# A change to a kernel

A Trainium2 kernel in raw Bass. Each change is traced through the code before it is run; then its result is given, and at the end why.

## The inputs

From the reference program:

~~~python
D_MODEL = 1024
BATCH = 1
SEQ = 512
DEPTH = 1
PLE_DIM = 256
HEAD_DIM = 64
D_CONF = 3 * D_MODEL // 8
D_SHORT = 3 * D_MODEL // 8
D_POOL = D_MODEL - D_CONF - D_SHORT
D_IN = 2 * D_CONF + 3 * D_SHORT + D_POOL
IN_SPLITS = tuple(int(v) for v in np.cumsum([D_CONF, D_CONF, D_SHORT, D_SHORT, D_SHORT]))
CONF_KERNEL = 31
SHORT_KERNEL = 3
POOL_WINDOWS = (2, 4, 8, 16)
N_POOL_GROUPS = len(POOL_WINDOWS)
POOL_GROUP = D_POOL // N_POOL_GROUPS
N_EXPERTS = 32
TOP_K = 4
D_EXPERT = D_MODEL
SWIGLU_LIMIT = 7.0
SWIGLU_ALPHA = 1.702
MOE_BLOCK = 128
LN_EPS = 1e-5
DEEPNORM_ALPHA = float((2 * DEPTH) ** 0.25)
DEEPNORM_BETA = float((8 * DEPTH) ** -0.25)
ATTN_WIDTH = D_MODEL // 2
ATTN_HEADS = 8
ATTN_HEAD_DIM = ATTN_WIDTH // ATTN_HEADS
DILATED_PAIRS = ((128, 1), (512, 4), (2048, 16))
ATTN_BLOCK = 128
ROPE_THETA = 10000.0
HGRN_WIDTH = D_MODEL - ATTN_WIDTH
HGRN_EXPAND = 128
HGRN_HEADS = HGRN_WIDTH // HGRN_EXPAND
HGRN_CHUNK = 16
NORM_EPS = 1e-6
def setup_inputs(seed=0):
    out = dict(first_inputs(seed))
    for name, value in second_inputs(seed + 1).items():
        if name != "x":
            out[name + "_2"] = value
    return out
def setup_inputs(seed=0):
    import zlib
    import numpy as np
    out = dict(_drawn_inputs(seed))
    spreads = {}
    factors = {'conv_a_b': 2.698,
     'ln_a_b': 3.908,
     'router_b': 2.71,
     'b_gate_up': 7.932,
     'b_down': 5.238,
     'norm1_w_2': 4.296,
     'hgrn_norm_w_2': 6.846,
     'norm2_w_2': 13.47,
     'final_norm_w_2': 7.444}
    for name, (base, spread) in spreads.items():
        noise = np.random.default_rng([zlib.crc32(name.encode()), seed]).standard_normal(out[name].shape)
        drawn = base * np.exp(spread * noise) if base else spread * noise
        out[name] = __import__('jax').numpy.asarray(drawn.astype(out[name].dtype))
    for name, factor in factors.items():
        out[name] = (out[name] * factor).astype(out[name].dtype)
    return out
~~~

## The kernel

This version passes the check below. Parts that the changes do not touch are left out, as marked.

~~~python
from contextlib import ExitStack
import numpy as np
import concourse.bass as bass
from concourse import mybir
ALU = mybir.AluOpType
ACT = mybir.ActivationFunctionType
AX = mybir.AxisListType
F32 = mybir.dt.float32
F32R = mybir.dt.float32r
I32 = mybir.dt.int32
U32 = mybir.dt.uint32
P = 128
S = 512
D = 1024
KT = D // P
TT = S // P
C_CONF = 384
NC_T = C_CONF // P
D_POOL = 256
CONV_A = 31
CONV_B = 3
POOL_PAD = 16
E = 32
TOPK = 4
ALPHA = float(2 ** 0.25)
LN_EPS = 1e-5
NORM_EPS = 1e-6
LIMIT = 7.0
SW_ALPHA = 1.702
TOP_GATE = float(LIMIT / (1.0 + np.exp(-SW_ALPHA * LIMIT)))
CAP = 96
BLOCKS = (S * TOPK + E * (CAP - 1)) // CAP
TABLE = BLOCKS + 2
LEAST_BLOCKS = -(-S * TOPK // CAP)
MAX_PER_EXPERT = -(-S // CAP)
META = 64
NB_META = 56
META_T = META - 1
META_LAST = META - 2
CHUNKS = 2
GU_PIECES = 8
PIECES = 12
ORDER = [0, 1, 10, 11, 2, 3, 4, 5, 6, 7, 8, 9]
PLACE = [ORDER.index(i) for i in range(PIECES)]
PAIRS = 4
HEADS = 8
DH = 64
SCALE = DH ** -0.5
HG_HEADS = 4
LEVELS = 9
AHEAD = 4
TILE_LEVELS = 7
O_AT = [17, 20, 23, 26]
FFN = 2816
FFN_T = FFN // P
NEG = -1.0e30
RING = 6
CH = 4096
HW = CH // 2
PRE = 10
PRE_SLOT = [0, 1, 2, 3, 4, 5, 3, 4, 5, 3]
RING2 = 3
POST = 9
FFN_HALVES = FFN_T + FFN_T // 2
FRAW = 3
FPAIRS = 3
PAR = {}
# ... lines 68 to 74 left out
N_PAR = _at
class Steps:
    def __init__(self, eng, sem, base=0):
        self.eng, self.sem, self.base, self.n = eng, sem, base, 0
    def __call__(self, ins):
        self.mark(ins)
        self.wait()
    def mark(self, ins):
        ins.then_inc(self.sem, 1)
        self.n += 1
    def wait(self):
        self.eng.wait_ge(self.sem, self.base + self.n)
def build(nc, a):
    ctx = ExitStack()
    with ctx:
        def sb(name, shape, dt=F32):
            return ctx.enter_context(nc.sbuf_tensor(name, shape, dt))
        def sem(name):
            return ctx.enter_context(nc.semaphore(name))
        parts = [CH, CH, CH, CH, 2 * CH]
        with ExitStack() as alias:
            ring_r = [alias.enter_context(nc.sbuf_tensor(f"ring_r{n}", [P, w], F32R)) for n, w in enumerate(parts)]
            room_r = alias.enter_context(nc.sbuf_tensor("room_r", [P, 24576], F32R))
# ... lines 98 to 109 left out
        small = sb("small", [P, 128])
        bank = [ctx.enter_context(nc.psum_tensor(f"bank{i}", [P, 512], F32)) for i in range(8)]
        def v(at, n):
            return room[:, at:at + n]
        def vr(at, n):
            return room_r[:, at:at + n]
        def ring_at(at, n, of=None):
            q = min(at // CH, 4)
            return (ring if of is None else of)[q][:, at - q * CH:at - q * CH + n]
        def slot(n):
            return ring_at(n * CH, CH)
        def pcol(name, n=0):
            return par[:, PAR[name] + n:PAR[name] + n + 1]
        eps_ln, eps_rms = pcol("eps", 0), pcol("eps", 1)
        ident = cst[:, 0:P]
        ones = cst[:, P:2 * P]
        before = cst[:, 2 * P:3 * P]
        xT = v(0, KT * S).rearrange("p (k t) -> p k t", k=KT)
        z = v(4096, 17 * S).rearrange("p (j t) -> p j t", j=17)
        UP = 544
        upad = v(12800, NC_T * UP).rearrange("p (i t) -> p i t", i=NC_T)
        cpad = v(14432, NC_T * 516).rearrange("p (i t) -> p i t", i=NC_T)
        PP = S + POOL_PAD
# ... lines 133 to 137 left out
        AV, AG, CG, BV, BG, PL = [0, 2, 4], [1, 3, 5], [6, 8, 10], [7, 9, 11], [14, 15, 16], [12, 13]
# ... lines 139 to 146 left out
        GT = v(9216, S)
# ... lines 148 to 169 left out
        w_lo = [ring_at(n * HW, HW, ring_r) for n in range(PIECES)]
        w_hi = [vr(at, HW) for at in (20480, 22528, 14336, 9216)]
        idx_tok = sb("idx_tok", [P, 1], U32)
        idx_row = sb("idx_row", [P, 1], U32)
# ... lines 174 to 200 left out
        AT = ring_at(4 * CH, 2 * CH).rearrange("p (h j t) -> p h j t", h=HG_HEADS, j=TT)
        c2 = slot(3)
        madd, cosT, sinT = (c2[:, n * S:(n + 1) * S] for n in range(1, 4))
        lmask = c2[:, 4 * S:4 * S + 8 * P].bitcast(I32).rearrange("p (l s) -> p l s", l=8)
        v_tok = v(10240, TT * S).rearrange("p (j c) -> p j c", j=TT)
        i_tok = v(12288, TT * S).rearrange("p (j c) -> p j c", j=TT)
        mix_att = rowvec[:, :].rearrange("p (m t) -> p m t", m=4)
        mix_hg = v(0, HG_HEADS * S).rearrange("p (m t) -> p m t", m=HG_HEADS)
        mixed = [mix_att[:, m, :] for m in range(4)] + [mix_hg[:, m, :] for m in range(HG_HEADS)]
        on = c2[:, 2 * S:6 * S].rearrange("p (j c) -> p j c", j=TT)
        junk = c2[:, 6 * S:7 * S]
        hms = small[:, 64:64 + TT * HG_HEADS]
        QB = [0, P, 3 * P, 6 * P]
        sc = [v(14336 + QB[i], (i + 1) * P) for i in range(TT)]
        ex = [v(20480 + QB[i], (i + 1) * P) for i in range(TT)]
        PB = [0, 4 * P, 8 * P, 7 * P]
        pTa = v(8192, 10 * P)
        probs = [pTa[:, PB[j]:PB[j] + S - j * P] for j in range(TT)]
        un2 = ring_at(4 * CH, CH).rearrange("p (i d) -> p i d", i=TT)
        u2T_hi = vr(0, KT * S).rearrange("p (k t) -> p k t", k=KT)
        u2T_lo = vr(20480, KT * S).rearrange("p (k t) -> p k t", k=KT)
        fraw_w = [ring_at(n * HW, HW) for n in (0, 1, 6)]
        fpair = [ring_at(n * CH, CH, ring_r) for n in (5, 1, 2)]
        f_hi = [q[:, 0:HW] for q in fpair]
        f_lo = [q[:, HW:CH] for q in fpair]
        kt_hi, kt_lo = (ring_at(at, 4 * S, ring_r).rearrange("p (k t) -> p k t", k=4) for at in (4 * CH, 4 * CH + HW))
        fact = v(4096, FFN_T * S).rearrange("p (f t) -> p f t", f=FFN_T)
        fsig = v(15360, 2 * S).rearrange("p (a t) -> p a t", a=2)
        outt = hn
        h_dram = nc.dram_tensor("h_rows", (S, D), F32).ap()
        sum_dram = nc.dram_tensor("sum_rows", (S + CAP, D), F32).ap()
        slot_dram = nc.dram_tensor("slot_rows", (TABLE * CAP, 4), U32).ap()
        names = """xT_in consts_in xtok_in start_in ln1_rows_in late_in table_zeroed h_out scattered y_out z_ready z_evac
# ... lines 234 to 239 left out
            un_ready unT_ready uT_done_a uT_done_v p_ready p_evac hsig_ready rot_done fK_ready lv_ready lv_upd
            lv_copied asum_ready p_evac_v vt_ready vt_evac o_ready o_evac ostd_ready on_ready oT_ready
            hmix_ready sc_ready sc_done e2_ready pn_ready pt_ready pt_evac pv_ready pv_evac o2_ready h3_ready
            un3_ready unT3_ready u2T_hi u2T_lo f_ready fs_ready f_evac fhi_done flo_done kt_hi kt_lo fd_ready h4_ready
            out_ready out_written pool_waited dve_steps pool_steps moe_dve lb_ready
# ... lines 245 to 252 left out
        post_used = ([("p_ready", 4 * (c + 1)) for c in range(5)] + [("vt_ready", 4), ("vt_ready", 8)]
                     + [("o2_ready", 7), ("o2_ready", 8)])
        assert len(pre_used) == PRE and len(post_used) == POST
        def chunk_cols(n):
            return {4: KT * P, 9: 2 * D}.get(n, CH)
        def chunk(eng, n):
            q = PRE_SLOT[n]
            eng.wait_ge(chunk_in[q], 16 * PRE_SLOT[0:n + 1].count(q))
            return slot(q)
        def after(b, s):
            return b * PIECES + (s + 1)
        def landed(eng, b, s):
            i = ORDER[s]
            eng.wait_ge(raw_in[i], b * 16 if i >= 10 else b * 16 + 16)
        def counted(edge, s):
            return 3 if edge and s in (1, 2) else 1
        def chunk2(eng, n):
            q = n % RING2
            eng.wait_ge(chunk_in[q], 16 * (PRE_SLOT.count(q) + n // RING2 + 1))
            return slot(n % RING2)
        def xt_bank(b, q):
            return bank[6 + q] if isinstance(b, int) and b == 0 else bank[q]
        def ffn_used(f):
            return 2 * f + 2 if f < FFN_T else 2 * FFN_T + (f - FFN_T) + 1
        block = ctx.enter_context(nc.Block())
        @block.sync
        def _(sp):
# ... lines 280 to 294 left out
            T = sp.value_load(meta[0:1, META_T:META_T + 1], min_val=LEAST_BLOCKS, max_val=BLOCKS)
            last = sp.value_load(meta[0:1, META_LAST:META_LAST + 1], min_val=LEAST_BLOCKS - 1, max_val=BLOCKS - 1)
            def block_loads(b, first):
                expert = sp.value_load(meta[0:1, bass.ts(b, 1)], min_val=0, max_val=E - 1)
                for i in range(PIECES):
                    if not first:
                        sp.wait_ge(s["used"], after(b, PLACE[i]) if i >= 10 else after(b - 1, PLACE[i]))
                    elif i == 6:
                        sp.wait_ge(s["plep_ready"], 2 * TT)
                    elif i == 10:
                        sp.wait_ge(s["pleg_ready"], 2 * TT)
                    sp.dma_start(raw_w[i], a["wmoe"][bass.ts(expert, 1), i].rearrange("o p n -> (o p) n"))\
                      .then_inc(raw_in[i], 16)
# ... lines 308 to 327 left out
            for f in range(FFN_HALVES):
                if f == 0:
                    sp.wait_ge(s["vt_ready"], 8)
                elif f == 2:
                    sp.wait_ge(s["sc_done"], HEADS * TT)
                    sp.wait_ge(s["oT_ready"], TT)
                elif f >= FRAW:
# ... lines 335 to 344 left out
        def _(pool):
# ... lines 346 to 377 left out
            T = pool.value_load(meta[0:1, META_T:META_T + 1], min_val=LEAST_BLOCKS, max_val=BLOCKS)
            def wait_counted(name, value):
                pool.wait_ge(s[name], value)
                pool.sem_inc(s["pool_waited"], 1)
            def gather(b):
                pool.tensor_copy(idx_tok[0:CAP, :], places[0:CAP, bass.ds(b, 1), 1]).then_inc(s["tok_kept"], 1)
                wait_counted("tok_kept", b + 1)
                pool.indirect_dma_start(xg[0:CAP, :], None, h_dram,
                                        bass.IndirectOffsetOnAxis(ap=idx_tok[0:CAP, :], axis=0))\
                    .then_inc(s["rows_in"], 16)
            def select(b):
                pool.tensor_copy(sel_cur, sel_all[:, bass.ds(b, 1)].broadcast_to([P, CAP])).then_inc(s["sel_ready"], 1)
            def keep_rows(b):
                pool.tensor_copy(idx_row[0:CAP, :], places[0:CAP, bass.ds(b, 1), 0]).then_inc(s["idx_kept"], 1)
                pool.tensor_copy(gate_cur[0:CAP, :], places[0:CAP, bass.ds(b, 1), 2].bitcast(F32)).then_inc(s["idx_kept"], 1)
            def rows_out(b):
                wait_counted("y_copied", b * 2 + 2)
                wait_counted("idx_kept", b * 2 + 2)
                pool.indirect_dma_start(sum_dram, bass.IndirectOffsetOnAxis(ap=idx_row[0:CAP, :], axis=0),
                                        y_sb[0:CAP, :], None, bounds_check=S + CAP - 1, compute_op=ALU.add)\
                    .then_inc(s["y_out"], 16)
            def block_pool(b, first):
                wait_counted("rows_in", b * 16 + 16)
                wait_counted("xt_ready", b + 1)
                gather(b + 1)
                if not first:
                    rows_out(b - 1)
                    wait_counted("y_out", b * 16)
                keep_rows(b)
                wait_counted("used", after(b, PLACE[4]))
                select(b + 1)
# ... lines 409 to 422 left out
        def _(act):
# ... lines 424 to 432 left out
            for j in range(17):
# ... lines 434 to 444 left out
                act.wait_ge(s["z_ready"], j + 1)
                act.activation(dst, bank[j % 4][:, :], ACT.Sigmoid if j in AG else ACT.Copy).then_inc(s["z_evac"], 1)
                if j == 8:
                    act.dma_start(hn, a["xtok"].rearrange("p (i d) -> p i d", i=TT)).then_inc(s["xtok_in"], 16)
# ... lines 449 to 486 left out
            def gathered_hi(b):
                act.wait_ge(s["xt_ready"], b + 1)
                for q in range(2):
                    ins = act.activation(xT_hi[:, 4 * q:4 * q + 4, 0:CAP],
                                         xt_bank(b, q)[:, 0:4 * CAP].rearrange("p (k s) -> p k s", k=4), ACT.Copy)
                ins.then_inc(s["x_hi"], 1)
            def ple_gate(g):
                act.wait_ge(s["pleg_ready"], g + 1)
                if g >= 4:
                    act.wait_ge(s["ple_evac"], g - 3)
                act.activation(sgate[g % 4], bank[1 + g % 2][:, :], ACT.Sigmoid)
                act.wait_ge(s["plep_ready"], g + 1)
                act.activation(pproj[g % 4], bank[3 + g % 2][:, :], ACT.Copy).then_inc(s["ple_parts"], 1)
            act.wait_ge(s["h_ready"], 2 * TT)
            act.wait_ge(s["hnT_ready"], KT)
            for g in range(2 * TT):
# ... lines 503 to 505 left out
                if g == 4:
                    act.wait_ge(s["gT_ready"], 1)
                    act.activation(GT[0:E, :], bank[6][0:E, :], ACT.Copy).then_inc(s["GT_ready"], 1)
                if g == 1:
                    act.wait_ge(s["bias_one"], 1)
                    act.activation(bias_tab, braw, ACT.Copy).then_inc(s["bias_hi"], 1)
            act.wait_ge(s["meta_ready"], 3)
            T = act.value_load(meta[0:1, META_T:META_T + 1], min_val=LEAST_BLOCKS, max_val=BLOCKS)
            def sigmoids(b, c):
                act.wait_ge(s["gate_done"], b * CHUNKS + (c + 1))
                act.activation(sig_sb[0:CAP, :], bank[2 * c][0:CAP, :], ACT.Sigmoid, scale=SW_ALPHA)\
                   .then_inc(s["sig_done"], 1)
            def turned_hi(b, c):
                act.wait_ge(s["turned"], b * CHUNKS + (c + 1))
                act.activation(actT_hi[:, 4 * c:4 * c + 4, 0:CAP],
                               bank[4 + c][:, 0:4 * CAP].rearrange("p (k s) -> p k s", k=4), ACT.Copy)\
                   .then_inc(s["act_hi"], 1)
            def outputs(b):
                act.wait_ge(s["used"], after(b + 1, 3))
                act.wait_ge(s["idx_kept"], b * 2 + 2)
                for n in range(2):
                    act.activation(y_sb[0:CAP, n * 512:(n + 1) * 512], bank[6 + n][0:CAP, :], ACT.Copy,
                                   scale=gate_cur[0:CAP, :]).then_inc(s["y_copied"], 1)
            def first_chunk(b, first=False):
                sigmoids(b, 0)
                split_hi(b, 9, first)
                split_hi(b, 10, first)
                turned_hi(b, 0)
                split_hi(b, 11, first)
# ... lines 535 to 540 left out
            with act.Fori(1, BLOCKS + 1) as b:
                with act.If(b <= T):
# ... lines 543 to 554 left out
                    with act.If(b == T):
                        sigmoids(b - 1, 1)
                        split_hi(b, 2, last=True)
                        turned_hi(b - 1, 1)
                        split_hi(b, 3)
# ... lines 560 to 568 left out
            for k in range(0, KT, 2):
                act.wait_ge(s["unT_ready"], k + 1)
                act.activation(uT[:, k, :], bank[k][:, :], ACT.Copy, scale=pcol("norm1", k)).then_inc(s["uT_done_a"], 1)
            act.wait_ge(s["lb_ready"], 1)
            act.activation(small[:, 0:2 * HG_HEADS], small[:, 0:2 * HG_HEADS], ACT.Exp).then_inc(s["lbe_ready"], 1)
            for j in range(20):
# ... lines 575 to 579 left out
                elif j < 12:
                    act.activation(hG[:, j - 8, :], bank[j % 2][:, :], ACT.Sigmoid).then_inc(s["hsig_ready"], 1)
                else:
                    m = j - 12
                    if m >= 2:
                        act.wait_ge(s["rot_done"], m - 1)
                    act.activation(raw[:, m % 2, :], bank[j % 2][:, :], ACT.Copy).then_inc(s["p_evac"], 1)
                    act.wait_ge(s["p_evac"], m + 1)
                    for q in range(4):
                        act.dma_start(swp[q * 32:(q + 1) * 32, m % 2, :], raw[(q ^ 1) * 32:(q ^ 1) * 32 + 32, m % 2, :])\
                           .then_inc(swap_in[m % 2], 16)
            def vt_out(g):
                act.wait_ge(s["vt_ready"], g + 1)
                if g == 0:
                    act.wait_ge(s["lv_ready"], LEVELS + 1)
                act.activation(v_tok[:, g, :] if g < 4 else i_tok[:, g - 4, :], bank[6 + g % 2][:, :], ACT.Copy)\
                   .then_inc(s["vt_evac"], 1)
            def probs_out(h):
                act.wait_ge(s["pt_ready"], TT * (h + 1))
                if h >= 1:
                    act.wait_ge(s["pv_ready"], h)
                act.activation(pTa[:, 0:S], bank[2][:, :], ACT.Copy)
                act.activation(pTa[:, S:2 * S], bank[3][:, :], ACT.Copy)
                act.activation(pTa[:, 2 * S:2 * S + 2 * P], bank[4][:, 0:2 * P], ACT.Copy).then_inc(s["pt_evac"], 1)
            def head_out(h):
                act.wait_ge(s["pv_ready"], h + 1)
                lo = (h % 2) * DH
                act.activation(mix_att[lo:lo + DH, h // 2, :], bank[5][lo:lo + DH, :], ACT.Copy)\
                   .then_inc(s["pv_evac"], 1)
            def hgrn_evac(j):
                act.wait_ge(s["o_ready"], j + 1)
                act.activation(on[:, j, :], bank[6][:, :], ACT.Copy)
                for h in range(HG_HEADS):
                    n = j * HG_HEADS + h
                    ins = act.activation(junk[:, h * P:(h + 1) * P], bank[6][:, h * P:(h + 1) * P], ACT.Square, accum_out=hms[:, n:n + 1])
                ins.then_inc(s["o_evac"], 1)
            def exps(u):
                i = u % TT
                act.wait_ge(s["sc_done"], u + 1)
                if u >= AHEAD:
                    act.wait_ge(s["pt_ready"], u - AHEAD + 1)
                act.activation(ex[i], sc[i], ACT.Exp, bias=att_s[:, i:i + 1], scale=-1.0,
                               accum_out=att_s[:, AHEAD + i:AHEAD + i + 1]).then_inc(s["e2_ready"], 1)
            for u in range(AHEAD):
                exps(u)
                vt_out(u)
            for u in range(HEADS * TT):
                h, i = divmod(u, TT)
                if u + AHEAD < HEADS * TT:
                    exps(u + AHEAD)
                if i == 1 and h >= 1:
                    head_out(h - 1)
                if i == 0 and 1 <= h <= TT:
                    vt_out(TT + h - 1)
                if u - 1 in O_AT:
                    hgrn_evac(O_AT.index(u - 1))
                if i == TT - 1:
                    probs_out(h)
            act.activation(hms, hms, ACT.Sqrt, bias=eps_rms, scale=1.0 / P).then_inc(s["ostd_ready"], 1)
            head_out(HEADS - 1)
            def ffn_hi(f):
                act.wait_ge(chunk_in[3 + f % FRAW], 16 * (PRE_SLOT.count(3 + f % FRAW) + f // FRAW + 1))
                if f >= FPAIRS:
                    act.wait_ge(s["f_ready"], ffn_used(f - FPAIRS))
                elif f >= 1:
                    act.wait_ge(s["o2_ready"], 2 * TT)
                act.activation(f_hi[f % FPAIRS], fraw_w[f % FRAW], ACT.Copy).then_inc(s["fhi_done"], 1)
            def tile_hi(k):
                act.wait_ge(s["f_evac"], k + 1)
                if k >= 4:
                    act.wait_ge(s["f_ready"], ffn_used(FFN_T + (k - 4) // 2))
                act.activation(kt_hi[:, k % 4, :], fact[:, k, :], ACT.Copy).then_inc(s["kt_hi"], 1)
            ffn_hi(0)
            for i in range(TT):
# ... lines 654 to 658 left out
            for k in range(KT):
                act.wait_ge(s["unT3_ready"], k + 1)
                act.activation(u2T_hi[:, k, :], bank[k][:, :], ACT.Copy, scale=pcol("norm2", k)).then_inc(s["u2T_hi"], 1)
            for f in range(FFN_T):
                ffn_hi(f + 1)
# ... lines 664 to 683 left out
        def _(pe):
            def accumulate(out, pairs):
                n = len(pairs)
                for k, (lhsT, rhs) in enumerate(pairs):
                    ins = pe.matmul(out, lhsT, rhs, start=(k == 0), stop=(k == n - 1))
                return ins
# ... lines 690 to 773 left out
            def gathered(b):
                pe.wait_ge(s["rows_in"], b * 16 + 16)
                for k in range(KT):
                    ins = pe.transpose(xt_bank(b, k // 4)[:, (k % 4) * CAP:(k % 4 + 1) * CAP],
                                       xg[0:CAP, k * P:(k + 1) * P], ident[0:CAP, 0:CAP])
                ins.then_inc(s["xt_ready"], 1)
# ... lines 780 to 793 left out
            T = pe.value_load(meta[0:1, META_T:META_T + 1], min_val=LEAST_BLOCKS, max_val=BLOCKS)
# ... lines 795 to 797 left out
            def product(out, x_hi, x_lo, w_hi, w_lo, start, stop):
                pe.matmul(out, x_hi, w_hi, start=start, stop=False, skip_group_check=True)
                pe.matmul(out, x_hi, w_lo, start=False, stop=False, skip_group_check=True)
                return pe.matmul(out, x_lo, w_hi, start=False, stop=stop, skip_group_check=True)
            def turn(b, c):
                pe.wait_ge(s["act_ready"], b * CHUNKS + (c + 1))
                for r in range(4):
                    ins = pe.transpose(bank[4 + c][:, r * CAP:(r + 1) * CAP],
                                       act_sb[c][0:CAP, r * P:(r + 1) * P], ident[0:CAP, 0:CAP])
                ins.then_inc(s["turned"], 1)
            def biases(c):
                for h in range(2):
                    q = 2 * c + h
                    pe.matmul(bank[q][0:CAP, :], sel_cur, bias_tab[:, q * 512:(q + 1) * 512], start=True, stop=False,
                              skip_group_check=True)
# ... lines 813 to 825 left out
            def down(b, s_, edge=False):
                i = ORDER[s_]
                d = i - GU_PIECES
                pe.wait_ge(s["lo_done"], after(b, s_))
                hi, lo = (w.rearrange("p (r c) -> p r c", r=2) for w in (w_hi[s_ % PAIRS], w_lo[i]))
                for r in range(2):
                    k = 2 * d + r
                    for n in range(2):
                        ins = product(bank[6 + n][0:CAP, :], actT_hi[:, k, 0:CAP], actT_lo[:, k, 0:CAP],
                                      hi[:, r, n * 512:(n + 1) * 512], lo[:, r, n * 512:(n + 1) * 512],
                                      k == 0, k == KT - 1)
                ins.then_inc(s["used"], counted(edge, s_))
            def rest_of_down(b, last=False):
                pe.wait_ge(s["act_lo"], b * CHUNKS)
                down(b, 2, last)
                down(b, 3)
# ... lines 842 to 879 left out
            def p_tile(j):
# ... lines 881 to 890 left out
                for k in range(KT):
                    if j == 0:
                        pe.wait_ge(s["uT_done_v" if k % 2 else "uT_done_a"], k // 2 + 1)
                    ins = pe.matmul(bank[j % 2][:, :], w[:, k, c:c + P], uT[:, k, :], start=(k == 0), stop=(k == KT - 1))
                ins.then_inc(s["p_ready"], 1)
            def level(n):
# ... lines 897 to 901 left out
                for h in range(HG_HEADS):
                    q0 = h * S
                    if n <= TILE_LEVELS:
                        for j in range(TT):
                            at = q0 + j * P
                            ins = pe.matmul(bank[2 + h][:, j * P:(j + 1) * P], hK[:, at:at + P], hQ[:, at:at + P],
                                            start=True, stop=True)
                    elif n == TILE_LEVELS + 1:
                        for j in range(2):
                            at = q0 + 2 * j * P
                            ins = pe.matmul(bank[2 + h][:, j * P:(j + 1) * P], hK[:, at:at + P],
                                            hQ[:, at + P:at + 2 * P], start=True, stop=True)
                    else:
                        for j in range(2):
                            ins = pe.matmul(bank[2 + h][:, 2 * j * P:2 * (j + 1) * P],
                                            hK[:, q0 + j * P:q0 + (j + 1) * P], hQ[:, q0 + 2 * P:q0 + 4 * P],
                                            start=True, stop=True)
                ins.then_inc(s["lv_ready"], 1)
            for j in range(8):
# ... lines 921 to 925 left out
            p_tile(19)
            def vt_step(n):
                g, k = divmod(n, KT)
                w = chunk2(pe, 5 + g // 4).rearrange("p (k c) -> p k c", k=KT)
                if k == 0 and g >= 2:
                    pe.wait_ge(s["vt_evac"], g - 1)
                i = g % 4
                ins = pe.matmul(bank[6 + g % 2][:, :], uT[:, k, i * P:(i + 1) * P], w[:, k, :], start=(k == 0), stop=(k == KT - 1))
                if k == KT - 1:
                    ins.then_inc(s["vt_ready"], 1)
            def hgrn_out(j):
                pe.wait_ge(s["vt_evac"], 8)
                pe.wait_ge(s["lv_copied"], LEVELS + 1)
                if j >= 1:
                    pe.wait_ge(s["o_evac"], j)
                for h in range(HG_HEADS):
                    for q in range(j + 1):
                        ins = pe.matmul(bank[6][:, h * P:(h + 1) * P], AT[:, h, q, j * P:(j + 1) * P],
                                        i_tok[:, q, h * P:(h + 1) * P], start=(q == 0), stop=(q == j), skip_group_check=True)
                ins.then_inc(s["o_ready"], 1)
            def hgrn_turn(j):
                pe.wait_ge(s["on_ready"], j // 2 + 1)
                if j >= 2:
                    pe.wait_ge(s["hmix_ready"], j - 1)
                for h in range(HG_HEADS):
                    ins = pe.transpose(bank[6 + j % 2][:, h * P:(h + 1) * P], on[:, j, h * P:(h + 1) * P], ident)
                ins.then_inc(s["oT_ready"], 1)
            def scores(u):
                h, i = divmod(u, TT)
                lo = (h % 2) * DH
                m = h // 2
                if u >= 2:
                    pe.wait_ge(s["sc_done"], u - 1)
                pe.matmul(bank[u % 2][:, 0:(i + 1) * P], qkT[lo:lo + DH, m, i * P:(i + 1) * P],
                          qkT[lo:lo + DH, 4 + m, 0:(i + 1) * P], start=True, stop=True).then_inc(s["sc_ready"], 1)
            def probs_T(u):
                h, i = divmod(u, TT)
                pe.wait_ge(s["pn_ready"], u + 1)
                if i == 0 and h >= 1:
                    pe.wait_ge(s["pt_evac"], h)
                for j in range(i + 1):
                    at = 3 * P if j == 3 else (i - j) * P
                    ins = pe.transpose(bank[(2, 3, 4, 3)[j]][:, at:at + P], ex[i][:, j * P:(j + 1) * P], ident)
                ins.then_inc(s["pt_ready"], 1)
            def head_values(h):
                lo = (h % 2) * DH
                pe.wait_ge(s["pt_evac"], h + 1)
                if h >= 2:
                    pe.wait_ge(s["pv_evac"], h - 1)
                for j in range(TT):
                    ins = pe.matmul(bank[5][lo:lo + DH, j * P:S], v_tok[:, j, h * DH:(h + 1) * DH],
                                    probs[j], start=(j == 0), stop=(j == TT - 1), skip_group_check=True)
                ins.then_inc(s["pv_ready"], 1)
            def w_out(g, first, last):
                i, n = divmod(g, 2)
                w = chunk2(pe, 7 + n).rearrange("p (k c) -> p k c", k=KT)
                for k in range(first, last):
                    ins = pe.matmul(bank[g][:, :], mixed[k][:, i * P:(i + 1) * P], w[:, k, :], start=(k == 0), stop=(k == KT - 1),
                                    skip_group_check=True)
                if last == KT:
                    ins.then_inc(s["o2_ready"], 1)
            pe.wait_ge(s["rot_done"], 8)
            pe.wait_ge(s["p_evac"], 8)
            for u in range(AHEAD):
                scores(u)
                for k in range(KT):
                    vt_step(u * KT + k)
            for u in range(HEADS * TT):
                h, i = divmod(u, TT)
                if u < 2 * KT:
                    vt_step(TT * KT + 2 * u)
                    vt_step(TT * KT + 2 * u + 1)
                if u in O_AT:
                    hgrn_out(O_AT.index(u))
                if i == 0 and h >= 1:
                    head_values(h - 1)
                probs_T(u)
                if u + AHEAD < HEADS * TT:
                    scores(u + AHEAD)
            pe.wait_ge(s["sc_done"], HEADS * TT)
            pe.wait_ge(s["pv_evac"], HEADS - 2)
            for g in range(2):
                w_out(g, 0, 3)
            head_values(HEADS - 1)
            for g in range(2, 5):
                w_out(g, 0, 3)
            for j in range(TT):
                hgrn_turn(j)
            pe.wait_ge(s["pv_evac"], HEADS)
            for g in range(5):
                w_out(g, 3, 4)
            pe.wait_ge(s["hmix_ready"], TT)
            for g in range(5):
                w_out(g, 4, KT)
            for g in range(5, 2 * TT):
                w_out(g, 0, KT)
            pe.wait_ge(s["h3_ready"], 2 * TT)
            for i in range(TT):
                pe.wait_ge(s["un3_ready"], i + 1)
                for k in range(KT):
                    ins = pe.transpose(bank[k][:, i * P:(i + 1) * P], un2[:, i, k * P:(k + 1) * P], ident)
                    if i == TT - 1:
                        ins.then_inc(s["unT3_ready"], 1)
            for f in range(FFN_T):
                pe.wait_ge(s["flo_done"], f + 1)
                if f >= 2:
                    pe.wait_ge(s["f_evac"], f - 1)
                hi, lo = (w[f % FPAIRS].rearrange("p (k c) -> p k c", k=KT) for w in (f_hi, f_lo))
                for n in range(2):
                    for k in range(KT):
                        if f == 0 and n == 0:
                            pe.wait_ge(s["u2T_lo"], k + 1)
                        ins = product(bank[2 * (f % 2) + n][:, :], hi[:, k, n * P:(n + 1) * P], lo[:, k, n * P:(n + 1) * P],
                                      u2T_hi[:, k, :], u2T_lo[:, k, :], k == 0, k == KT - 1)
                    ins.then_inc(s["f_ready"], 1)
            pe.wait_ge(s["f_evac"], FFN_T)
            for c in range(FFN_T // 2):
                f = FFN_T + c
                pe.wait_ge(s["flo_done"], f + 1)
                pe.wait_ge(s["kt_lo"], 2 * c + 2)
                hi, lo = (w[f % FPAIRS].rearrange("p (r c) -> p r c", r=2) for w in (f_hi, f_lo))
                for i in range(TT):
                    for n in range(2):
                        for r in range(2):
                            k = 2 * c + r
                            ins = product(bank[2 * i + n][:, :], kt_hi[:, k % 4, i * P:(i + 1) * P],
                                          kt_lo[:, k % 4, i * P:(i + 1) * P], hi[:, r, n * 512:(n + 1) * 512],
                                          lo[:, r, n * 512:(n + 1) * 512], k == 0, k == FFN_T - 1)
                    if c == FFN_T // 2 - 1:
                        ins.then_inc(s["fd_ready"], 1)
# ... lines 1056 to 1058 left out
        def _(dve):
            step = Steps(dve, s["dve_steps"])
            def shifted_sum(out, buf, lo, shift, hi=P):
                return dve.tensor_tensor(out[lo:hi], buf[lo:hi, POOL_PAD:PP], buf[lo:hi, POOL_PAD - shift:PP - shift],
                                         ALU.add)
            dve.wait_ge(s["consts_in"], 16 * 9)
# ... lines 1065 to 1076 left out
            def short(i):
                dve.wait_ge(s["z_evac"], 8 + 2 * i)
                step(dve.tensor_tensor(cpad[:, i, CONV_B - 1:CONV_B - 1 + S], z[:, CG[i], :], z[:, BV[i], :], ALU.mult))
                o = z[:, CG[i], :]
                for k in range(CONV_B):
                    w = pcol("conv_b_w", i * CONV_B + k)
                    if k == 0:
                        step(dve.tensor_scalar(o, cpad[:, i, 0:S], w, None, ALU.mult))
                    else:
                        step(dve.scalar_tensor_tensor(o, cpad[:, i, k:k + S], w, o, ALU.mult, ALU.add))
# ... lines 1087 to 1117 left out
            def row_stats(i, src, ready):
                for q in range(2):
                    step.mark(dve.bn_stats(stats[:, q, :], src[:, q * 512:(q + 1) * 512]))
                step.wait()
                dve.bn_aggr(mva[:, i, :], stats[:, :, :].rearrange("p a b -> p (a b)")).then_inc(ready, 1)
# ... lines 1123 to 1195 left out
            def split_lo(b, s_, edge=False):
                i = ORDER[s_]
                dve.wait_ge(s["hi_done"], after(b, s_))
                dve.tensor_tensor(w_lo[i], raw_w[i], w_hi[s_ % PAIRS].bitcast(F32), ALU.subtract)\
                   .then_inc(s["lo_done"], counted(edge, s_))
# ... lines 1201 to 1216 left out
            T = dve.value_load(meta[0:1, META_T:META_T + 1], min_val=LEAST_BLOCKS, max_val=BLOCKS)
            def gathered_lo(b):
                dve.wait_ge(s["x_hi"], b + 1)
                for q in range(2):
                    ins = dve.tensor_tensor(xT_lo[:, 4 * q:4 * q + 4, 0:CAP],
                                            xt_bank(b, q)[:, 0:4 * CAP].rearrange("p (k s) -> p k s", k=4),
                                            xT_hi[:, 4 * q:4 * q + 4, 0:CAP].bitcast(F32), ALU.subtract)
                ins.then_inc(s["x_lo"], 1)
            def turned_lo(b, c):
                dve.wait_ge(s["act_hi"], b * CHUNKS + (c + 1))
                dve.tensor_tensor(actT_lo[:, 4 * c:4 * c + 4, 0:CAP],
                                  bank[4 + c][:, 0:4 * CAP].rearrange("p (k s) -> p k s", k=4),
                                  actT_hi[:, 4 * c:4 * c + 4, 0:CAP].bitcast(F32), ALU.subtract)\
                   .then_inc(s["act_lo"], 1)
            def activations(b, c):
                own = Steps(dve, s["moe_dve"], b * (2 * CHUNKS) + 2 * c)
                up, sig = up_sb[0:CAP, :], sig_sb[0:CAP, :]
                dve.wait_ge(s["used"], after(b, 5 + 4 * c))
                own.mark(dve.tensor_scalar(up, bank[2 * c + 1][0:CAP, :], 1.0 - LIMIT, 1.0 + LIMIT, ALU.max, ALU.min))
                dve.wait_ge(s["sig_done"], b * CHUNKS + (c + 1))
                own(dve.tensor_tensor(sig, bank[2 * c][0:CAP, :], sig, ALU.mult))
                dve.scalar_tensor_tensor(act_sb[c][0:CAP, :], sig, TOP_GATE, up, ALU.min, ALU.mult)\
                   .then_inc(s["act_ready"], 1)
            def first_chunk(b, first=False):
                activations(b, 0)
                split_lo(b, 9, first)
                split_lo(b, 10, first)
                turned_lo(b, 0)
                split_lo(b, 11, first)
# ... lines 1246 to 1267 left out
            def combine(i):
                dve.wait_ge(sum_in[i], 16)
                row_stats(i, acc[:, i, :], s["v2_ready"])
            def second_norm(i):
                if i == 0:
                    dve.wait_ge(s["ln2_rows_in"], 32)
                dve.wait_ge(s["v2_ready"], i + 1)
                dve.scalar_tensor_tensor(acc[:, i, :], acc[:, i, :], mva[:, i, 0:1], rowvec[:, 0:D], ALU.subtract, ALU.mult)\
                   .then_inc(s["x2_ready"], 1)
                dve.wait_ge(s["s2_ready"], i + 1)
                step(dve.reciprocal(rstd[:, i:i + 1], rstd[:, i:i + 1]))
                dve.wait_ge(s["x2_ready"], 2 * i + 1)
                dve.scalar_tensor_tensor(h2[:, i, :], acc[:, i, :], rstd[:, i:i + 1], rowvec[:, D:2 * D], ALU.mult, ALU.add)\
                   .then_inc(s["x2_ready"], 1)
            def first_rms(i):
                dve.wait_ge(s["ss_ready"], 2 * i + 2)
                step(dve.reciprocal(rstd[:, 4 + i:5 + i], rstd[:, 4 + i:5 + i]))
                dve.tensor_scalar(un[:, i, :], h2[:, i, :], rstd[:, 4 + i:5 + i], None, ALU.mult).then_inc(s["un_ready"], 1)
# ... lines 1286 to 1316 left out
            def rotate(m):
                dve.wait_ge(s["p_evac"], m + 1)
                if m == 0:
                    dve.wait_ge(s["c2_in"], 32)
                step.mark(dve.tensor_tensor(qkT[:, m, :], raw[:, m % 2, :], cosT, ALU.mult))
                dve.wait_ge(swap_in[m % 2], 64 * (m // 2 + 1))
                step(dve.tensor_tensor(swp[:, m % 2, :], swp[:, m % 2, :], sinT, ALU.mult))
                dve.tensor_tensor(qkT[:, m, :], qkT[:, m, :], swp[:, m % 2, :], ALU.add).then_inc(s["rot_done"], 1)
            for n in range(LEVELS + 1):
# ... lines 1326 to 1330 left out
                elif n < LEVELS:
                    L = 1 << (n - 1)
# ... lines 1333 to 1335 left out
                    N = HG_HEADS * S // (2 * L)
# ... lines 1337 to 1343 left out
                for h in range(HG_HEADS):
                    src = bank[2 + h]
                    if n <= TILE_LEVELS:
                        diag = AT[:, h, :, :].rearrange("p j t -> p (j t)")
                        for j in range(TT):
                            at = j * (S + P)
                            ins = dve.copy_predicated(diag[:, at:at + P], lmask[:, n, :], src[:, j * P:(j + 1) * P])
                    elif n == TILE_LEVELS + 1:
                        for j in range(2):
                            ins = dve.tensor_copy(AT[:, h, 2 * j, (2 * j + 1) * P:(2 * j + 2) * P],
                                                  src[:, j * P:(j + 1) * P])
                    else:
                        ins = dve.tensor_copy(AT[:, h, 0:2, 2 * P:4 * P], src[:, :].rearrange("p (j t) -> p j t", j=2))
                ins.then_inc(s["lv_copied"], 1)
# ... lines 1358 to 1365 left out
            def masked(u):
                i = u % TT
                w = (i + 1) * P
                dve.wait_ge(s["sc_ready"], u + 1)
                dve.tensor_tensor_reduce(sc[i], bank[u % 2][:, 0:w], madd[:, S - w:S], -SCALE, -NEG * 4,
                                         ALU.add, ALU.min, att_s[:, i:i + 1]).then_inc(s["sc_done"], 1)
            def weighted(u):
                i = u % TT
                total = att_s[:, AHEAD + i:AHEAD + i + 1]
                dve.wait_ge(s["e2_ready"], u + 1)
                step(dve.reciprocal(total, total))
                dve.tensor_scalar(ex[i], ex[i], total, None, ALU.mult).then_inc(s["pn_ready"], 1)
            for u in range(AHEAD):
                masked(u)
            for u in range(HEADS * TT):
                weighted(u)
                if u + AHEAD < HEADS * TT:
                    masked(u + AHEAD)
            dve.wait_ge(s["ostd_ready"], 1)
            step(dve.reciprocal(hms, hms))
            for q in range(2):
                part = on[:, 2 * q:2 * q + 2, :].rearrange("p j (h c) -> p (j h) c", h=HG_HEADS)
                dve.tensor_tensor(part, part, hms[:, 8 * q:8 * q + 8].unsqueeze(2).broadcast_to([P, 8, P]), ALU.mult)\
                   .then_inc(s["on_ready"], 1)
            for j in range(TT):
                dve.wait_ge(s["oT_ready"], j + 1)
                dve.tensor_tensor(mix_hg[:, :, j * P:(j + 1) * P], bank[6 + j % 2][:, :].rearrange("p (h t) -> p h t", h=HG_HEADS),
                                  hG[:, :, j * P:(j + 1) * P], ALU.mult).then_inc(s["hmix_ready"], 1)
            def ffn_lo(f):
                dve.wait_ge(s["fhi_done"], f + 1)
                dve.tensor_tensor(f_lo[f % FPAIRS], fraw_w[f % FRAW], f_hi[f % FPAIRS].bitcast(F32), ALU.subtract)\
                   .then_inc(s["flo_done"], 1)
            def tile_lo(k):
                dve.wait_ge(s["kt_hi"], k + 1)
                dve.tensor_tensor(kt_lo[:, k % 4, :], fact[:, k, :], kt_hi[:, k % 4, :].bitcast(F32), ALU.subtract)\
                   .then_inc(s["kt_lo"], 1)
# ... lines 1402 to 1441 left out
def constants():
# ... lines 1443 to 1467 left out
    for n in range(TILE_LEVELS):
        L = 1 << n
# ... lines 1470 to 1472 left out
def kernel(**inputs):
# ... lines 1474 to 1476 left out
    def cols(w, tiles):
        w = w.reshape(w.shape[0] // P, P, -1, P)[:, :, tiles, :]
        return w.transpose(1, 0, 2, 3).reshape(P, -1)
    def per_channel(w):
        n = w.shape[0]
        return w.reshape(n, -1, P).transpose(2, 1, 0).reshape(P, -1)
    def pack(chunks):
        out = np.zeros((len(chunks), P, CH), np.float32)
        for n, c in enumerate(chunks):
            out[n, :, 0:c.shape[1]] = c
        return out
    w_in = x["w_in"][0]
    order = [0, 3, 1, 4, 2, 5, 9, 12, 10, 13, 11, 14, 15, 16, 6, 7, 8]
    w_out = x["w_out"][0]
# ... lines 1491 to 1508 left out
    arrays["par"] = np.concatenate(
        [per_channel(x["conv_a_w"][0]), per_channel(x["conv_a_b"]), per_channel(x["ln_a_g"]), per_channel(x["ln_a_b"]),
# ... lines 1511 to 1513 left out
         np.tile(np.array([[LN_EPS, NORM_EPS]], np.float32), (P, 1)), c.pop("expert")], axis=1)
    poolw = np.zeros((2, P, P), np.float32)
    for g in range(4):
        lo = (g % 2) * 64
# ... lines 1518 to 1533 left out
    for k, val in arrays.items():
        handles[k[3:]] = nc.dram_tensor(k, val.shape, mybir.dt.from_np(val.dtype), kind="ExternalInput").ap()
    handles["out"] = nc.dram_tensor("out_0", (S, D), F32, kind="ExternalOutput").ap()
# ... lines 1537 to 1540 left out
~~~

## The check

Each version is built for the chip and then run in the instruction-level simulator with its race detector on. The run must end, and the outputs must be finite and agree with the reference within bounds. A version can fail by a data race, a semaphore race, a deadlock, NaN or inf, wrong values, a read of memory that it has not written, or a refusal by the build. The simulator fills memory that was never written with NaN and refuses most reads of bytes that still belong to an earlier tile.

## Change 1, to the kernel above

~~~diff
--- before.py
+++ after.py
@@ -50,7 +50,9 @@
 LEVELS = 9
 AHEAD = 4
 TILE_LEVELS = 7
-O_AT = [17, 20, 23, 26]
+VT_STEPS = [3 * KT, 3 * KT + 4, 4 * KT] + [4 * KT + (3 * n + 1) // 2 for n in range(1, 22)] + [8 * KT] * 9
+VT_DONE = [next(u for u in range(HEADS * TT) if VT_STEPS[u + 1] >= KT * (g + 1)) for g in range(3, 8)]
+O_AT = [24, 26, 28, 30]
 FFN = 2816
 FFN_T = FFN // P
 NEG = -1.0e30
@@ -213,9 +215,7 @@
         QB = [0, P, 3 * P, 6 * P]
         sc = [v(14336 + QB[i], (i + 1) * P) for i in range(TT)]
         ex = [v(20480 + QB[i], (i + 1) * P) for i in range(TT)]
-        PB = [0, 4 * P, 8 * P, 7 * P]
-        pTa = v(8192, 10 * P)
-        probs = [pTa[:, PB[j]:PB[j] + S - j * P] for j in range(TT)]
+        pTa = [v(8192 + QB[i], (i + 1) * P) for i in range(TT)]
         un2 = ring_at(4 * CH, CH).rearrange("p (i d) -> p i d", i=TT)
         u2T_hi = vr(0, KT * S).rearrange("p (k t) -> p k t", k=KT)
         u2T_lo = vr(20480, KT * S).rearrange("p (k t) -> p k t", k=KT)
@@ -594,15 +594,14 @@
                     act.wait_ge(s["lv_ready"], LEVELS + 1)
                 act.activation(v_tok[:, g, :] if g < 4 else i_tok[:, g - 4, :], bank[6 + g % 2][:, :], ACT.Copy)\
                    .then_inc(s["vt_evac"], 1)
-            def probs_out(h):
-                act.wait_ge(s["pt_ready"], TT * (h + 1))
-                if h >= 1:
-                    act.wait_ge(s["pv_ready"], h)
-                act.activation(pTa[:, 0:S], bank[2][:, :], ACT.Copy)
-                act.activation(pTa[:, S:2 * S], bank[3][:, :], ACT.Copy)
-                act.activation(pTa[:, 2 * S:2 * S + 2 * P], bank[4][:, 0:2 * P], ACT.Copy).then_inc(s["pt_evac"], 1)
+            def probs_out(u):
+                i = u % TT
+                act.wait_ge(s["pt_ready"], u + 1)
+                if u >= TT:
+                    act.wait_ge(s["pv_ready"], u - TT + 1)
+                act.activation(pTa[i], bank[2 + u % 2][:, 0:(i + 1) * P], ACT.Copy).then_inc(s["pt_evac"], 1)
             def head_out(h):
-                act.wait_ge(s["pv_ready"], h + 1)
+                act.wait_ge(s["pv_ready"], TT * (h + 1))
                 lo = (h % 2) * DH
                 act.activation(mix_att[lo:lo + DH, h // 2, :], bank[5][lo:lo + DH, :], ACT.Copy)\
                    .then_inc(s["pv_evac"], 1)
@@ -620,21 +619,23 @@
                     act.wait_ge(s["pt_ready"], u - AHEAD + 1)
                 act.activation(ex[i], sc[i], ACT.Exp, bias=att_s[:, i:i + 1], scale=-1.0,
                                accum_out=att_s[:, AHEAD + i:AHEAD + i + 1]).then_inc(s["e2_ready"], 1)
+            vt_out(0)
+            vt_out(1)
             for u in range(AHEAD):
                 exps(u)
-                vt_out(u)
+            vt_out(2)
             for u in range(HEADS * TT):
                 h, i = divmod(u, TT)
+                probs_out(u)
                 if u + AHEAD < HEADS * TT:
                     exps(u + AHEAD)
-                if i == 1 and h >= 1:
+                if i == 2 and h >= 1:
                     head_out(h - 1)
-                if i == 0 and 1 <= h <= TT:
-                    vt_out(TT + h - 1)
-                if u - 1 in O_AT:
-                    hgrn_evac(O_AT.index(u - 1))
-                if i == TT - 1:
-                    probs_out(h)
+                if u in VT_DONE:
+                    vt_out(3 + VT_DONE.index(u))
+                if u in O_AT:
+                    hgrn_evac(O_AT.index(u))
+            act.wait_ge(s["o_evac"], TT)
             act.activation(hms, hms, ACT.Sqrt, bias=eps_rms, scale=1.0 / P).then_inc(s["ostd_ready"], 1)
             head_out(HEADS - 1)
             def ffn_hi(f):
@@ -961,20 +962,20 @@
             def probs_T(u):
                 h, i = divmod(u, TT)
                 pe.wait_ge(s["pn_ready"], u + 1)
-                if i == 0 and h >= 1:
-                    pe.wait_ge(s["pt_evac"], h)
+                if u >= 2:
+                    pe.wait_ge(s["pt_evac"], u - 1)
                 for j in range(i + 1):
-                    at = 3 * P if j == 3 else (i - j) * P
-                    ins = pe.transpose(bank[(2, 3, 4, 3)[j]][:, at:at + P], ex[i][:, j * P:(j + 1) * P], ident)
+                    ins = pe.transpose(bank[2 + u % 2][:, j * P:(j + 1) * P], ex[i][:, j * P:(j + 1) * P], ident)
                 ins.then_inc(s["pt_ready"], 1)
-            def head_values(h):
+            def values(u):
+                h, i = divmod(u, TT)
                 lo = (h % 2) * DH
-                pe.wait_ge(s["pt_evac"], h + 1)
-                if h >= 2:
+                pe.wait_ge(s["pt_evac"], u + 1)
+                if i == 0 and h >= 2:
                     pe.wait_ge(s["pv_evac"], h - 1)
-                for j in range(TT):
-                    ins = pe.matmul(bank[5][lo:lo + DH, j * P:S], v_tok[:, j, h * DH:(h + 1) * DH],
-                                    probs[j], start=(j == 0), stop=(j == TT - 1), skip_group_check=True)
+                for j in range(i + 1):
+                    ins = pe.matmul(bank[5][lo:lo + DH, i * P:(i + 1) * P], v_tok[:, j, h * DH:(h + 1) * DH],
+                                    pTa[i][:, j * P:(j + 1) * P], start=(j == 0), stop=(j == i), skip_group_check=True)
                 ins.then_inc(s["pv_ready"], 1)
             def w_out(g, first, last):
                 i, n = divmod(g, 2)
@@ -984,30 +985,32 @@
                                     skip_group_check=True)
                 if last == KT:
                     ins.then_inc(s["o2_ready"], 1)
+            for n in range(2 * KT):
+                vt_step(n)
             pe.wait_ge(s["rot_done"], 8)
             pe.wait_ge(s["p_evac"], 8)
             for u in range(AHEAD):
                 scores(u)
-                for k in range(KT):
-                    vt_step(u * KT + k)
+            for n in range(2 * KT, 3 * KT):
+                vt_step(n)
             for u in range(HEADS * TT):
-                h, i = divmod(u, TT)
-                if u < 2 * KT:
-                    vt_step(TT * KT + 2 * u)
-                    vt_step(TT * KT + 2 * u + 1)
+                for n in range(VT_STEPS[u], VT_STEPS[u + 1]):
+                    vt_step(n)
                 if u in O_AT:
                     hgrn_out(O_AT.index(u))
-                if i == 0 and h >= 1:
-                    head_values(h - 1)
+                if u >= 2:
+                    values(u - 2)
                 probs_T(u)
                 if u + AHEAD < HEADS * TT:
                     scores(u + AHEAD)
             pe.wait_ge(s["sc_done"], HEADS * TT)
-            pe.wait_ge(s["pv_evac"], HEADS - 2)
-            for g in range(2):
-                w_out(g, 0, 3)
-            head_values(HEADS - 1)
+            w_out(0, 0, 3)
+            values(HEADS * TT - 2)
+            w_out(1, 0, 3)
+            values(HEADS * TT - 1)
             for g in range(2, 5):
+                if g == 2:
+                    pe.wait_ge(s["pt_evac"], HEADS * TT)
                 w_out(g, 0, 3)
             for j in range(TT):
                 hgrn_turn(j)
@@ -1377,8 +1380,11 @@
                 dve.tensor_scalar(ex[i], ex[i], total, None, ALU.mult).then_inc(s["pn_ready"], 1)
             for u in range(AHEAD):
                 masked(u)
+            weighted(0)
+            weighted(1)
             for u in range(HEADS * TT):
-                weighted(u)
+                if u + 2 < HEADS * TT:
+                    weighted(u + 2)
                 if u + AHEAD < HEADS * TT:
                     masked(u + AHEAD)
             dve.wait_ge(s["ostd_ready"], 1)
~~~

### Trace

1. Hunks in order:
- VT_STEPS, VT_DONE and O_AT: the schedule tables.
- pTa: one 10P buffer becomes four row tiles at 8192+QB.
- probs_out: per unit, from bank 2+u%2. head_out waits for `pv_ready` 4(h+1).
- ACT loop: vt_out(0), vt_out(1) precede the exps. head_out moves to i==2, and an `o_evac` wait is added.
- probs_T and values: per unit, using banks 2/3 and 5, `pt_evac`, `pv_ready`, `pv_evac`.
- PE loop: 16 vt steps move ahead of the `rot_done` wait. The tail is reordered and its `pv_evac` wait is removed.
- DVE: weighted runs two units ahead.

2. Tables. VT_STEPS has 3+21+9 = 33 entries: 24, 28, 32, 34, 35, 37, ..., entry 7 = 40, entry 12 = 47, 13 = 49, 18 = 56, 23 onward = 64. Index u+1 reaches at most 32, so it stays inside. The PE issues 0..15, then 16..23, then 24..63 in the loop: each step once. VT_DONE is the first u with entry u+1 at least 32, 40, 48, 56, 64, giving [1, 6, 12, 17, 22]. The names used are defined above it.

3. Can the vt steps stall? Group g waits `vt_evac` >= g-1. g=2 needs 1, and ACT's vt_out(0) needs only `vt_ready` 1 and `lv_ready` 10, both earlier on the PE. g=3 at u=0 needs 2, issued by ACT before the exps. g=4 at u=2 needs 3 (vt_out(2), before the loop). g=5 at u=7 needs 4 (ACT u=1). g=6 at u=12 needs 5 (ACT u=6). g=7 at u=18 needs 6 (ACT u=12). Each producer comes earlier; bank 6+g%2 is reused only after its copy.

4. Are banks 6/7 and the weights ready for the early steps? The p_tile code waited on both `uT_done` semaphores, so the transposes in banks 6/7 were read out. Levels use banks 2..5. Chunk 5 loads after `p_ready` 12 and chunk 6 after 16, through `post_used`; neither depends on `rot_done`.

5. Does the earlier vt_out(0) overwrite live data at 10240? `lv_ready` 10 means the PE has finished reading hK and hQ. The old order also placed it after exps(0), hence after `sc_done` 1 and every rotation. The addresses of raw, swp and hK are left out, so an overlap of raw or swp with v_tok cannot be established. This remains a residual risk, with no fault in the printed lines.

6. Transpose buffers. Unit u uses bank 2+u%2. For u=2 the PE waits `pt_evac` 1, which is probs_out(0) on bank 2; u=31 waits 30, probs_out(29) on bank 3. Width is at most 4P = 512 columns, one bank. Tile i occupies 8192+QB[i], ending at 9472, below v_tok. Rewriting pTa[i] at u waits `pv_ready` u-3, exactly values(u-4). The first write follows `pt_ready` 1, hence `pn_ready` 1, hence all earlier DVE work, the level copies from bank 2 included.

7. Does values(3) see v_tok[3]? The PE issues it at u=5, while its explicit wait for `vt_evac` 4 comes only at u=7. It waits `pt_evac` 4, from probs_out(3). ACT issued vt_out(3) in iteration 1, before that. The Trainium skill's PSUM page gives ScalarE a strict FIFO queue, and the increment fires on completion of a later ACT instruction; the old three-copy probs_out relied on the same thing. values(0) follows vt_step(32)'s wait for 3, which covers v_tok[0..2] for values(0..2). Closed.

8. Accumulation in bank 5. Each unit's j=0 matmul starts with start=True and clears written bits over that head's two quadrants. The previous column group has already completed on the PE, and bits do not erase data. j=1..i then add in the same columns. Tile j of pTa[i] is keys × queries and v_tok[:, j] is keys × channels, so the causal sum is unchanged.

9. Can ACT's read of bank 5 meet a PE write? Take h=2: values(8) waits `pt_evac` 9 and `pv_evac` 1. head_out(1) may still read partitions 64..127 while values(9) writes 0..63. The old `pt_evac` wait ordered these, and that order is gone. The Trainium skill's PSUM page finds different quadrants of one bank clean when accessed together; the halves never share a quadrant. Within one half, `pv_evac` h-1 orders head_out(h-2) before values(4h). No conflict by that rule.

10. Head count: head_out(h-1) at ACT u=4h+2 needs `pv_ready` 4h; values(4h-1) is issued at PE u=4h+1. The last needs 32, satisfied by values(31) in the tail.

11. Loop progress. At trip u the DVE runs weighted(u+2), needing exps(u+2) from ACT trip u-2, then masked(u+4), needing scores(u+4) from PE trip u. PE trip u needs `pn_ready` u+1 (DVE trip u-2), `pt_evac` u-1 (ACT trip u-2) and `sc_done` u+3 (DVE trip u-2). ACT trip u needs PE trip u and `sc_done` u+5. No cycle. masked(u+4) overwrites sc[i] after weighted(u) waited for exps(u). exps(u+4) overwrites ex[i] after `pt_ready` u+1.

12. HGRN. PE hgrn_out at 24, 26, 28, 30; `vt_evac` 8 comes from ACT u=22. The `o_evac` waits of 1, 2, 3 meet ACT evacuations at 24, 26, 28. The last accumulators come at u=30, close to the Sqrt, and the added `act.wait_ge(s["o_evac"], TT)` closes that read after write. ffn_hi(0) writes over the AT room only after hgrn_evac(3) saw `o_ready` 4.

13. The removed `pv_evac` 6 wait: w_out(0,0,3) reads heads 0..5. values(28), at PE u=30, already waits `pv_evac` 7-1 = 6. Banks 0/1 are covered by `sc_done` 32, bank 2 by `pt_evac` 32, bank 5 by `pv_evac` 8, banks 6/7 by `hmix_ready`. Closed.

14. Weighing: nothing printed fails. The riskiest new access is bank 5, written by values(4h+1) beside head_out(h-1), closed by the disjoint halves `lo:lo + DH` and `pv_evac` h-1. The hidden placement of raw and swp against v_tok is the remaining doubt, along with how finely the checker treats a shared bank. The forecast is a pass.

Verdict before the run: it passes the check (chance of passing: 82 in 100).

### Result

The version passed the check. It also gave the right result on a Trainium2 chip.

## Why change 1 passed

A near version failed with a data race:

~~~text
RaceCondition: Single-core race (core 0)
READ(small) without proper synchronization with prior op WRITE(small) which is Activation instruction #871, but this READ is only synchronized with Activation instructions through #867.
Prior Instruction I-1303 : ACT Activation out=[dt.float32@ring3_set+3072:[[4096, 128], [1, 128]], dt.float32@small_set+76:[[128, 128], [1, 1]]] in=[dt.float32@bank6_set:[[512, 128], [1, 128]], 0, 1, 0] func=ActivationFunctionType.Square 
[cut]
~~~

From that version to this one:

~~~diff
--- before.py
+++ after.py
@@ -636,4 +636,5 @@
                 if u in O_AT:
                     hgrn_evac(O_AT.index(u))
+            act.wait_ge(s["o_evac"], TT)
             act.activation(hms, hms, ACT.Sqrt, bias=eps_rms, scale=1.0 / P).then_inc(s["ostd_ready"], 1)
             head_out(HEADS - 1)
~~~

The easiest place to break is the ACT read of `hms` after the loop. `hgrn_evac(3)` moves from ACT trip 27 to trip 30. In the old order, `probs_out(6)` followed it, PE waited on `pt_evac` 7 in `head_values(6)`, and ACT's last `probs_out` waited on `pv_ready` 7. That chain covered the accumulators.

After trip 30, the new order has only `probs_out(31)`. It waits for `pt_ready` 32, which is reached behind `pt_evac` 30 from `probs_out(29)`, and for `pv_ready` 28. Both chains come from ACT work before the evacuation.

The near version's message names the write `small_set+76`, which is `hms` column 12: j=3, h=0 of the Square activations. The read was synchronised only through #867, likely `probs_out(29)`. The reader is likely the Sqrt; the cut message does not print it. `act.wait_ge(s["o_evac"], TT)` waits for the fourth increment, attached to the last Square.

The rule comes from the message: program order on ACT does not order a read after an accumulator write. The Trainium skill's VectorE page agrees, measuring a ScalarE accumulator output read stale as the next op's `scale`. The near version on a chip: not run.

The trace in hindsight. The forecast was right. Step 12 decided it: it named the Sqrt's read after write and the added `o_evac` wait. It did not trace why the old order needed no such wait, namely the `pt_evac` 7 and `pv_ready` 7 chain. Recounted: VT_DONE [1, 6, 12, 17, 22], the `vt_evac` waits, pTa's end at 9472 and `pv_evac` 6 at trip 30. Steps 4 and 5 touched left-out lines; step 5 left open raw or swp against v_tok. The simulator pass shows no race there in that run, and its acceptance answers, for that run, step 14's doubt about how finely the checker treats a shared bank. The chip result shows only a right output in its run. Step 14 ranked bank 5 as riskiest, while the near version's fault lay at `hms`.

To carry over. When accumulator-writing activations move later in a schedule, trace the last one to its same-engine reader and check that some semaphore wait, direct or through another engine, still covers it once the intervening waits are regrouped.
